# A change to a kernel

A Trainium2 kernel in raw Bass. Each change is traced through the code before it is run; then its result is given, and at the end why.

## The inputs

From the reference program:

~~~python
D_MODEL = 1024
BATCH = 1
SEQ = 2048
DEPTH = 1
DEC_BATCH = 8
DEC_SEQ = 8
PAST_LEN = 4096
PAGE_SIZE = 128
HEAD_DIM = 64
H_A = 4
H_B = 6
H_C = 6
D_A = H_A * HEAD_DIM
D_B = H_B * HEAD_DIM
D_C = H_C * HEAD_DIM
D_MIX = D_A + D_B + D_C
D_FF = 4 * D_MODEL
DILATIONS = ((128, 1), (512, 4), (2048, 16))
MAX_WINDOW = 2048
BLK = 128
MLSTM_CHUNK = 128
RMS_EPS = 1e-6
SB_BIAS_INIT = -8.0
PROJ_SIZES = (D_A, D_A, D_A, D_A, H_A, H_A, D_B, D_B, D_B, D_C, D_C, D_C)
PROJ_COLS = sum(PROJ_SIZES)
kernel_name = 'hymba_mlstm_dilated_stickbreaking_step'
_drawn_inputs = setup_inputs
def setup_inputs(seed: int = 0) -> dict:
    key = jax.random.key(seed)
    ks = jax.random.split(key, 24)
    nrm = jax.random.normal
    n_pages = PAST_LEN // PAGE_SIZE
    n_phys = (DEC_BATCH * n_pages * 5) // 4
    wb = min(MAX_WINDOW, PAST_LEN)
    page_table = jax.random.permutation(ks[9], n_phys)[:DEC_BATCH * n_pages]
    page_table = page_table.reshape(DEC_BATCH, n_pages).astype(jnp.int32)
    return {
        'x_prompt': nrm(ks[0], (BATCH, SEQ, D_MODEL), jnp.float32),
        'x_sample': nrm(ks[1], (DEC_BATCH, DEC_SEQ, D_MODEL), jnp.float32),
        'state_mlstm_c': 0.1 * nrm(ks[2], (DEPTH, DEC_BATCH, H_A, HEAD_DIM, HEAD_DIM), jnp.float32),
        'state_mlstm_n': 0.5 * nrm(ks[3], (DEPTH, DEC_BATCH, H_A, HEAD_DIM), jnp.float32),
        'state_mlstm_m': 0.5 * nrm(ks[4], (DEPTH, DEC_BATCH, H_A), jnp.float32),
        'cache_win_k': nrm(ks[5], (DEPTH, DEC_BATCH, wb, H_B, HEAD_DIM), jnp.float32),
        'cache_win_v': nrm(ks[6], (DEPTH, DEC_BATCH, wb, H_B, HEAD_DIM), jnp.float32),
        'cache_sb_k': nrm(ks[7], (DEPTH, n_phys, PAGE_SIZE, H_C, HEAD_DIM), jnp.float32),
        'cache_sb_v': nrm(ks[8], (DEPTH, n_phys, PAGE_SIZE, H_C, HEAD_DIM), jnp.float32),
        'page_table': page_table,
        'w_in': nrm(ks[10], (DEPTH, D_MODEL, PROJ_COLS), jnp.float32) * D_MODEL ** -0.5,
        'b_igate': 0.1 * nrm(ks[11], (DEPTH, H_A), jnp.float32),
        'b_fgate': 3.0 + 0.1 * nrm(ks[12], (DEPTH, H_A), jnp.float32),
        'b_sb': SB_BIAS_INIT + 0.1 * nrm(ks[21], (DEPTH, H_C), jnp.float32),
        'g_mlstm': 1.0 + 0.05 * nrm(ks[13], (DEPTH, D_A), jnp.float32),
        'w_out': nrm(ks[14], (DEPTH, D_MIX, D_MODEL), jnp.float32) * D_MIX ** -0.5,
        'g_pre_mix': 1.0 + 0.05 * nrm(ks[15], (DEPTH, D_MODEL), jnp.float32),
        'g_post_mix': 1.0 + 0.05 * nrm(ks[16], (DEPTH, D_MODEL), jnp.float32),
        'g_pre_mlp': 1.0 + 0.05 * nrm(ks[17], (DEPTH, D_MODEL), jnp.float32),
        'g_post_mlp': 1.0 + 0.05 * nrm(ks[18], (DEPTH, D_MODEL), jnp.float32),
        'w_up': nrm(ks[19], (DEPTH, D_MODEL, D_FF), jnp.float32) * D_MODEL ** -0.5,
        'w_down': nrm(ks[20], (DEPTH, D_FF, D_MODEL), jnp.float32) * D_FF ** -0.5,
    }
def setup_inputs(seed=0):
    import zlib
    import numpy as np
    out = dict(_drawn_inputs(seed))
    spreads = {}
    factors = {'b_sb': 8.0}
    for name, (base, spread) in spreads.items():
        noise = np.random.default_rng([zlib.crc32(name.encode()), seed]).standard_normal(out[name].shape)
        drawn = base * np.exp(spread * noise) if base else spread * noise
        out[name] = __import__('jax').numpy.asarray(drawn.astype(out[name].dtype))
    for name, factor in factors.items():
        out[name] = (out[name] * factor).astype(out[name].dtype)
    return out
~~~

## The kernel

This version passes the check below. Parts that the changes do not touch are left out, as marked.

~~~python
from contextlib import ExitStack
import concourse.bass as bass
from concourse import mybir
F32 = mybir.dt.float32
F32R = mybir.dt.float32r
I32 = mybir.dt.int32
ALU = mybir.AluOpType
ACT = mybir.ActivationFunctionType
AX = mybir.AxisListType
P = 128
D = 1024
KD = D // P
# ... lines 13 to 15 left out
SEQ = 2048
NT = SEQ // P
# ... lines 18 to 23 left out
PAGES, PAGE = 32, 128
# ... lines 25 to 46 left out
    def sb(self, name, shape, dt=F32):
        return self.ctx.enter_context(self.nc.sbuf_tensor(f"{self.phase}_{name}", shape, dt))
    def at(self, name, shape, place, dt=F32):
        n = 4
        for x in shape[1:]:
            n *= x
        tile = self.nc.alloc_sbuf_tensor_at(f"{self.phase}_{name}", shape, dt, offset=place[0])
        place[0] += -(-n // 32) * 32
        assert place[0] <= place[1]
        return tile
    def ps(self, name, shape):
        return self.ctx.enter_context(self.nc.psum_tensor(f"{self.phase}_{name}", shape, F32))
    def sem(self, name):
        self.sems.append(self.nc.alloc_semaphore(f"{self.phase}_{name}"))
        return self.sems[-1]
# ... lines 62 to 72 left out
def project_phase(nc, A, S, O, F):
    TILES = NT + 1
    WIDE = 3 * NC
    with ExitStack() as ctx:
        m = Mem(nc, ctx, "p1")
        WH, WL, first_free = [None, None], [None, None], []
# ... lines 79 to 83 left out
        WS = [m.sb(f"WS{i}", [P, WIDE]) for i in range(2)]
# ... lines 85 to 93 left out
        PT = [m.sb(f"PT{i}", [P, WIDE]) for i in range(2)]
# ... lines 95 to 192 left out
        h_out = [m.sem(f"h_out{i}") for i in range(3)]
# ... lines 194 to 210 left out
        RAW = PT + WS
# ... lines 212 to 314 left out
        def _(sp):
# ... lines 316 to 322 left out
            def tokens(t):
                if t >= 2:
                    sp.wait_ge(ss_ok, t - 1)
                if t < NT:
                    sp.dma_start(X[t % 2][:, :], A["x_prompt"][t * P:(t + 1) * P, :]).then_inc(x_in[t % 2], 16)
                    return
                for half in range(2):
                    sp.dma_start(X[t % 2][half * NS:(half + 1) * NS, :], A["x_sample"][:, :]).then_inc(x_in[t % 2], 16)
# ... lines 331 to 451 left out
        def _(act):
# ... lines 453 to 460 left out
            def high(t):
                act.wait_ge(turned, t + 1)
                if t >= 3:
                    act.wait_ge(mm_ok, 3 * (t - 2))
                    act.wait_ge(h_out[t % 3], 32 * (t // 3))
                for h in range(2):
                    ins = act.activation(HH[t % 3][:, 4 * h:4 * h + 4, :], HP[:, h, :].rearrange("p (k t) -> p k t", k=4), ACT.Copy)
                ins.then_inc(hi_ok, 1)
                if t == 0:
                    for k in range(2, KD):
                        scaled(k)
                act.activation(X[t % 2][:, :], X[t % 2][:, :], ACT.Square, accum_out=ss[:, t:t + 1]).then_inc(ss_ok, 1)
                act.wait_ge(ss_ok, t + 1)
                act.activation(ms[:, t:t + 1], ss[:, t:t + 1], ACT.Sqrt, scale=1.0 / D, bias=eps[:, :]).then_inc(ms_ok, 1)
# ... lines 475 to 547 left out
        def _(dve):
# ... lines 549 to 559 left out
            def low(t):
# ... lines 561 to 880 left out
class FirstPair:
    CH = 512
# ... lines 883 to 885 left out
        self.first = self.last - 8 * SEQ - 32
# ... lines 887 to 890 left out
    def load(self, eng, S, q):
        cols = slice(q * self.CH, (q + 1) * self.CH)
        eng.dma_start(self.Q[:, cols], S["qkT"][GC, :, cols]).then_inc(self.first_in[q], 16)
        eng.dma_start(self.K[:, cols], S["qkT"][GC + 3, :, cols]).then_inc(self.first_in[q], 16)
class FirstHead:
# ... lines 896 to 902 left out
    def load(self, eng, S):
        for dst, src in ((self.Q, S["qkT"][GB]), (self.K, S["qkT"][GB + 3])):
            for a in range(2):
                eng.dma_start(dst[a * HD:(a + 1) * HD, :], src[0:HD, 0:SEQ]).then_inc(self.qk_in, 16)
def stick_prompt_phase(nc, A, S, O, F, H):
    CH, QT_ = 512, 4
# ... lines 909 to 928 left out
    with ExitStack() as ctx:
# ... lines 930 to 937 left out
        T = [m.sb(f"T{i}", [P, CH]) for i in range(NT_)]
        m.sb("apart", [P, (F.last - nc.sbuf_base + 3) // 4])
# ... lines 940 to 997 left out
        def _(sp):
            def store(n):
                g, c = divmod(n, SEQ // CH)
                sp.wait_ge(y_ok, n + 1)
                sp.dma_start(S["yT"][g + 5:g + 6, :, c * CH:(c + 1) * CH].rearrange("a p t -> p (a t)"), YS[n % 2][:, :]).then_inc(y_out[n % 2], 16)
            def load(g):
                i = g % 2
                if g >= 2:
                    sp.wait_ge(av_ok, opening[4 * (g - 1)])
                sp.dma_start(Q[i][:, :], S["qkT"][g + GC:g + GC + 1, :, 0:SEQ].rearrange("a p t -> p (a t)")).then_inc(qkv_in[i], 16)
                sp.dma_start(K[i][:, :], S["qkT"][g + GC + 3:g + GC + 4, :, 0:SEQ].rearrange("a p t -> p (a t)")).then_inc(qkv_in[i], 16)
                sp.dma_start(V[i][:, :, :], O["p_sv"][:, g * P:(g + 1) * P].rearrange("(b p) n -> p b n", p=P)).then_inc(qkv_in[i], 16)
# ... lines 1010 to 1020 left out
        def _(act):
# ... lines 1022 to 1034 left out
            def evict(v, h):
# ... lines 1036 to 1039 left out
                act.activation(T[(2 * v + h) % NT_][:, a:CH], TP[h][:, a:CH], ACT.Copy).then_inc(ta_ok, 1)
# ... lines 1041 to 1057 left out
        def _(dve):
# ... lines 1059 to 1081 left out
            def evict(v, h):
# ... lines 1083 to 1086 left out
                dve.tensor_copy(T[(2 * v + h) % NT_][:, a:CH], TP[h][:, a:CH]).then_inc(tv_ok, 1)
# ... lines 1088 to 1146 left out
def dilated_prompt_phase(nc, A, S, O, T, H):
# ... lines 1148 to 1161 left out
    def tokens(x, b, u, first, n):
        if b == 0:
            return x[:, (u + first) * P:(u + first + n) * P]
        if b == 1:
            lo = (u // 4 + first) * P
            return x.rearrange("p (m f) -> p f m", f=4)[:, u % 4, lo:lo + n * P]
        return x.rearrange("p (m f) -> p f m", f=16)[:, u, :]
    def pieces(b, u):
# ... lines 1170 to 1185 left out
    with ExitStack() as ctx:
# ... lines 1187 to 1256 left out
        def _(sp):
            def load_qk(h):
# ... lines 1259 to 1261 left out
                for dst, src in ((Q[i], S["qkT"][GB + g]), (K[i], S["qkT"][GB + 3 + g])):
                    for a in range(2):
                        sp.dma_start(dst[a * HD:(a + 1) * HD, :], src[d, 0:SEQ]).then_inc(qk_in[i], 16)
# ... lines 1265 to 1297 left out
            for i in range(2):
                sp.wait_ge(H.y_out[i], 16 * 6)
# ... lines 1300 to 1361 left out
        def _(act):
# ... lines 1363 to 1376 left out
            def high(h, i):
                c = slice(i * 512, (i + 1) * 512)
                if h == 0 and i == 0:
                    act.wait_ge(H.qk_in, 64)
                elif i == 0:
                    act.wait_ge(qk_in[h % 3], 64 * (h // 3 + (h % 3 > 0)))
                    if h >= 2:
                        act.wait_ge(sa_ok, upto(h - 2, CY - 1))
                act.activation(QH[h % 2][:, c], Q[h % 3][:, c], ACT.Copy)
                act.activation(KH[h % 2][:, c], K[h % 3][:, c], ACT.Copy).then_inc(h_ok, 1)
# ... lines 1387 to 1545 left out
class SampleState:
# ... lines 1547 to 1550 left out
        self.first = place[0]
# ... lines 1552 to 1568 left out
    def load(self, eng, A, S):
        eng.dma_start(self.X[:, :], S["nat"][SEQ:SEQ + NS, KA:QB]).then_inc(self.loaded, 16)
        eng.dma_start(self.QT[:, :, :], S["qkT"][0:2, :, SEQ:SEQ + NS].rearrange("g p t -> p g t")).then_inc(self.loaded, 16)
        for h in range(2):
            half = slice(h * HD, (h + 1) * HD)
            eng.dma_start(self.KZ[half, h, :, :], S["qkT"][2:4, half, SEQ:SEQ + NS].rearrange("g p t -> p g t")).then_inc(self.loaded, 16)
        eng.dma_start(self.bias[:, 0:HA], row_bcast(A["b_igate"], NS)).then_inc(self.loaded, 16)
        eng.dma_start(self.bias[:, HA:2 * HA], row_bcast(A["b_fgate"], NS)).then_inc(self.loaded, 16)
        eng.dma_start(self.C0[0:HD, :, :, :], A["state_c"].rearrange("b h e d -> e b h d")).then_inc(self.loaded, 16)
        eng.dma_start(self.C0[HD:HD + 1, :, :, :], A["state_n"].rearrange("(a b) h d -> a b h d", a=1)).then_inc(self.loaded, 16)
        eng.dma_start(self.gm[:, :, :].rearrange("p h e -> p (h e)"), row_bcast(A["g_mlstm"], NS)).then_inc(self.loaded, 16)
        for q in range(DB):
            eng.dma_start(self.mr[q * DT:(q + 1) * DT, :], A["state_m"][q:q + 1, :].broadcast_to([DT, HA])).then_inc(self.loaded, 16)
# ... lines 1582 to 1622 left out
class CachedWindow:
# ... lines 1624 to 1641 left out
        self.first = nc.sbuf_base + 4 * DB * PAGES + 2 * 4 * PagedCache.NP * NC
# ... lines 1643 to 1662 left out
    def load(self, eng, b, dst, src, landed):
        i, seq = b % self.NK, src[b, :, :]
        far = seq[0:1536, :].rearrange("(n r) c -> n r c", r=16)[:, 0:8, :]
        eng.dma_start(dst[i][:, 0:4, :], far[0:64].rearrange("n (a j) c -> n a (j c)", a=2)).then_inc(landed[i], 16)
        eng.dma_start(dst[i][:, 4:6, :], far[64:96].rearrange("n (a j) c -> n a (j c)", a=4)).then_inc(landed[i], 16)
        eng.dma_start(dst[i][:, 6:self.TL, :], seq[1536:WIN, :].rearrange("(p j) c -> p j c", j=4)).then_inc(landed[i], 16)
# ... lines 1669 to 1678 left out
        m.sb("apart", [P, (W.end - nc.sbuf_base + 3) // 4])
# ... lines 1680 to 1918 left out
class PagedCache:
    NP, NG, EARLY = 8, 4, 4
# ... lines 1921 to 1933 left out
    def load(self, eng, dst, src, landed, pages, q):
        for r in range(self.NP):
            eng.dma_start(dst[q][:, r, :], src[bass.ds(pages[self.NP - 1 - r], 1), :, :].rearrange("a p c -> p (a c)")).then_inc(landed[q], 16)
# ... lines 1937 to 1951 left out
def dilated_sample_phase(nc, A, S, O, W, G):
    PAIRS, HT_, TL, HW = 3, 2 * DT, W.TL, 32
# ... lines 1954 to 1959 left out
    with ExitStack() as ctx:
# ... lines 1961 to 1963 left out
        m.sb("apart", [P, (W.end - nc.sbuf_base + 3) // 4])
# ... lines 1965 to 1968 left out
        PT = [m.sb(f"PT{i}", [P, TL + 1, R]) for i in range(2)]
# ... lines 1970 to 1988 left out
        def _(pool):
            pool.wait_ge(G.t_in, 16)
            for i, q in enumerate((3, 0, 1, 2)):
                pages = G.pages_of(mybir.EngineType.Pool, 0, q)
                pool.wait_ge(ok["av"], DB - G.EARLY + i + 1)
                G.load(pool, G.V, A["cache_sb_v"], G.v_in, pages, q)
        @block.sync
        def _(sp):
# ... lines 1997 to 2002 left out
            for i, q in enumerate((3, 0, 1, 2)):
                pages = G.pages_of(mybir.EngineType.SP, 0, q)
                sp.wait_ge(ok["kt_ps"], (DB - G.EARLY + i + 1) * NBANK)
# ... lines 2006 to 2180 left out
def stick_sample_phase(nc, A, S, O, W, G, E):
    NP, PAIRS, HT_ = G.NP, 3, 2 * DT
    NG, C = PAGES // NP, PAIRS * HT_
# ... lines 2184 to 2186 left out
    with ExitStack() as ctx:
# ... lines 2188 to 2199 left out
        EE = m.sb("E", [P, NP, C])
        L = [m.sb(f"L{i}", [P, NP, C]) for i in range(2)]
        SL = [m.sb(f"SL{i}", [P, NP + 1, C]) for i in range(2)]
        AR = m.sb("AR", [P, NP, C])
        T = [m.sb(f"T{i}", [P, NP, PAIRS, HW]) for i in range(2)]
        SI = m.sb("SI", [P, DB, C])
# ... lines 2206 to 2351 left out
        def _(dve):
# ... lines 2353 to 2396 left out
            dve.tensor_copy(BB[:, 1:NP, :], BB[:, 0:1, :].broadcast_to([P, NP - 1, C])).then_inc(bb_ok, 1)
# ... lines 2398 to 2413 left out
            for n in range(N):
# ... lines 2415 to 2428 left out
                src = SI[:, b, :] if q == 0 else SL[1 - s][:, NP, :]
                dve.tensor_copy(SL[s][:, 0, :], src).then_inc(s_ok, 1)
# ... lines 2431 to 2451 left out
        def _(pe):
# ... lines 2453 to 2546 left out
            values(N - 1)
# ... lines 2548 to 2554 stand in the diff
        self.mem = m = Mem(nc, ctx, "fc", kept=True)
        H, low, top = self.H, -(-nc.sbuf_base // 32) * 32, nc.sbuf_usable_end // 32 * 32
        self.TH, self.TL = [None] * 4, [None] * 4
        self.first = top - 8 * 7 * 4 * H
        split = [self.first, top]
        for kk in (3, 2, 1, 0):
            self.TL[kk] = m.at(f"TL{kk}", [P, 7, H], split, F32R)
            self.TH[kk] = m.at(f"TH{kk}", [P, 7, H], split, F32R)
# ... lines 2563 to 2570 stand in the diff
        self.raw_in, self.tt_ok, self.th_ok, self.tl_ok = (m.sem(x) for x in ("raw_in", "tt_ok", "th_ok", "tl_ok"))
        self.ahead = top - 12 * D
        early = [self.ahead, top]
        later = [low, low + 20 * D]
# ... lines 2575 to 2578 left out
        self.w_in = [m.sem(f"w_in{i}") for i in range(6)]
    def tokens(self, eng, S, t):
# ... lines 2581 to 2601 stand in the diff
        pool.tensor_tensor(C[1][:, :], b[3], C[0][:, :], ALU.subtract).then_inc(self.tt_ok, 1)
        pool.tensor_tensor(C[2][:, :], b[3], b[1], ALU.subtract).then_inc(self.tt_ok, 1)
        pool.wait_ge(self.tt_ok, 4 * kk + 2)
        pool.tensor_tensor(C[3][:, :], b[2], C[1][:, :], ALU.subtract).then_inc(self.tt_ok, 1)
    def high(self, act, kk):
# ... lines 2607 to 2630 stand in the diff
        ident = m.sb("ident", [P, P])
        Y = [m.sb("Y", [P, KD, P]), E.Y[1]]
        YH = [m.sb(f"YH{i}", [P, KD, P], F32R) for i in range(2)]
        YL = [m.sb(f"YL{i}", [P, KD, P], F32R) for i in range(2)]
        X = [m.sb(f"X{i}", [P, D]) for i in range(2)]
        X1 = [m.sb(f"X1{i}", [P, D]) for i in range(2)]
# ... lines 2637 to 2642 stand in the diff
        HP = m.ps("HP", [P, 2, 512])
        w_in = E.w_in + [m.sem(f"w_in{i}") for i in range(6, KD)]
# ... lines 2645 to 2651 left out
        yl_ok = m.sem("yl_ok")
# ... lines 2653 to 2661 left out
        x1_out, h_out = E.x1_out, E.h_out
        block = ctx.enter_context(nc.Block(no_gpsimd_drain=True))
        TILES = NT + 1
# ... lines 2665 to 2667 left out
        def _(sp):
            def load_w(k):
                sp.dma_start(W[k][:, :], A["w_out"][k * P:(k + 1) * P, :]).then_inc(w_in[k], 16)
            def load(t):
                s, cols = t % 2, slice(t * P, t * P + P)
                if t >= 2:
                    sp.wait_ge(yl_ok, t - 1)
                if t == NT:
                    sp.wait_ge(E.s_out, 32)
                sp.dma_start(Y[s][:, :, :], S["yT"][:, :, cols].rearrange("g p t -> p g t")).then_inc(y_in[s], 16)
# ... lines 2678 to 2693 left out
            for t in range(TILES):
                s = t % 2
                if t + 2 < TILES:
                    load(t + 2)
                    load_x(t + 2)
                sp.wait_ge(x1_ok, t + 1)
                sp.dma_start(S["x1"][t * P:t * P + P, :], X1[s][:, :]).then_inc(x1_out[s], 16)
                sp.wait_ge(h_ok, t + 1)
                sp.dma_start(S["hT"][:, :, t * P:t * P + P].rearrange("g p t -> p g t"), H[s][:, :, :]).then_inc(h_out[s], 16)
                if t == 6:
                    sp.wait_ge(wl_ok, 2 * KD)
                    sp.wait_ge(E.s_out, 32)
                    for i in range(2):
# ... lines 2707 to 2712 stand in the diff
        @block.gpsimd
        def _(pool):
            def high(t):
                s = t % 2
                if t == 0:
                    pool.wait_ge(E.y_in[0], 16)
                else:
                    pool.wait_ge(y_in[s], 16 * ((t + 1) // 2))
                if t >= 2:
                    pool.wait_ge(z_ok, t - 1)
                pool.tensor_copy(YH[s][:, :, :], y_tile(t)[:, :, :]).then_inc(yh_ok, 1)
            for t in range(TILES):
                high(t)
                if t == 0:
                    pool.memset(eps[:, :], EPS).then_inc(consts, 1)
                    pool.memset(ident[:, :], 0.0).then_inc(consts, 1)
                    pool.wait_ge(consts, 2)
                    pool.affine_select(out=ident[:, :], in_=ident[:, :], compare_op=ALU.not_equal, fill=1.0, base=0,
# ... lines 2731 to 2736 stand in the diff
                cols = slice(half * 512, half * 512 + 512)
                for k in range(KD):
# ... lines 2739 to 2741 left out
            for t in range(TILES):
                s = t % 2
                act.wait_ge(z_ok, t + 1)
                if t >= 2:
                    act.wait_ge(turned, t - 1)
# ... lines 2747 to 2752 stand in the diff
                act.activation(st[s][:, 4:5], st[s][:, 3:4], ACT.Sqrt, scale=1.0 / D, bias=eps[:, :]).then_inc(root_ok, 1)
                if t in (8, 11, 14):
                    E.high(act, (t - 8) // 3)
        @block.vector
        def _(dve):
            def low(t):
                s = t % 2
                dve.wait_ge(yh_ok, t + 1)
                dve.tensor_tensor(YL[s][:, :, :], y_tile(t)[:, :, :], YH[s][:, :, :].bitcast(F32), ALU.subtract).then_inc(yl_ok, 1)
            for half in range(2):
                cols = slice(half * 512, half * 512 + 512)
                for k in range(KD):
                    if half == 0 and k == 1:
                        low(0)
                    dve.wait_ge(wh_ok, half * KD + k + 1)
                    dve.tensor_tensor(WL[:, k, cols], W[k][:, cols], WH[:, k, cols].bitcast(F32), ALU.subtract).then_inc(wl_ok, 1)
            low(1)
            dve.wait_ge(g_in, 32)
            for t in range(TILES):
# ... lines 2772 to 2775 left out
                if t >= 2:
                    dve.wait_ge(x1_out[s], 16 * (t // 2))
# ... lines 2778 to 2780 left out
                dve.wait_ge(x_in[s], 16 * (t // 2 + 1) + (16 if t == NT else 0))
# ... lines 2782 to 2787 stand in the diff
                dve.tensor_scalar(XN[s][:, :], X1[s][:, :], st[s][:, 5:6], None, ALU.mult).then_inc(xn_ok, 1)
                if t in (8, 11, 14):
# ... lines 2790 to 2795 stand in the diff
                for h in range(2):
                    ins = dve.tensor_tensor(H[s][:, 4 * h:4 * h + 4, :], HP[:, h, :].rearrange("p (k t) -> p k t", k=4),
# ... lines 2798 to 2800 left out
        def _(pe):
            def project(t):
                s = t % 2
                pe.wait_ge(yl_ok, t + 1)
                if t >= 2:
                    pe.wait_ge(v_ok, t - 1)
                for h in range(2):
                    cols = slice(h * 512, h * 512 + 512)
                    for k in range(KD):
# ... lines 2810 to 2812 left out
                        pe.matmul(Z[s][:, h, :], YH[s][:, k, :], WL[:, k, cols], start=False, stop=False)
# ... lines 2814 to 2830 left out
def mlp_phase(nc, A, S, O, E):
    CH, H = 704, 352
    NCH = (SEQ + NS) // CH
    TILES = NT + 1
    PAIRS, GRP = KF // 2, 2
    NG = PAIRS // GRP
    RW, RB, AHEAD = 4, 3, 3
# ... lines 2838 to 2841 left out
    SUMS = ("S1", "S3", "S2", "S4")
    def prepared(c, kk):
        return 7 * (4 * c + kk - E.EARLY if c else kk - E.EARLY)
# ... lines 2845 to 2878 left out
    with ExitStack() as ctx:
# ... lines 2880 to 2882 left out
        m.sb("apart", [P, (E.low + 16 * D - nc.sbuf_base + 3) // 4])
# ... lines 2884 to 2886 left out
        RAW = [m.sb(f"RAW{i}", [P, 4, H]) for i in range(2)]
        SC = m.sb("SC", [P, 4, 4, P])
        WD = [m.sb(f"WD{i}", [P, 4, P]) for i in range(RB)]
        WH = [m.sb(f"WH{i}", [P, 4, P], F32R) for i in range(RW)]
        WL = [m.sb(f"WL{i}", [P, 4, P], F32R) for i in range(RW)]
        UH = [m.sb(f"UH{i}", [P, 2, CH], F32R) for i in range(3)]
        UL = [m.sb(f"UL{i}", [P, 2, CH], F32R) for i in range(3)]
        V = m.sb("V", [P, H])
        C = [m.sb(f"C{i}", [P, H]) for i in range(4)]
        acc = m.sb("acc", [P, KD, CH])
        st = [m.sb(f"st{i}", [P, 3]) for i in range(2)]
        assert nc.sbuf_base <= E.first
        UP = [m.ps(f"UP{i}", [P, 2, 512]) for i in range(2)]
        DP = [m.ps(f"DP{i}", [P, 2, 512]) for i in range(2)]
        consts = m.sem("consts")
        moved = m.sem("moved")
        wd_in = [m.sem(f"wd_in{i}") for i in range(RB)]
        h0_in = m.sem("h0_in")
        raw_in = [m.sem(f"raw_in{i}") for i in range(2)]
        x_in = m.sem("x_in")
        g_in = m.sem("g_in")
        tt_ok = m.sem("tt_ok")
        th_ok = m.sem("th_ok")
        tl_ok = m.sem("tl_ok")
# ... lines 2911 to 2933 left out
        def up_bank(i):
            return UP[i // 2][:, i % 2, 0:H]
        def down_bank(i):
            return DP[i % 4 // 2][:, i % 2, 0:H]
        def turned_tile(c, q):
            return DP[q % 2] if c < NCH - 1 or q % 4 < 2 else UP[q % 2]
        def piece(c, kk, b):
            if c == 0:
                return acc[:, kk + 4 * (b // 2), b % 2 * H:(b % 2 + 1) * H]
            return RAW[kk % 2][:, b, :]
        def x_tile(c, q):
            if c < NCH - 1:
                return RAW[0][:, :, :].rearrange("p a n -> p (a n)")[:, 0:D]
# ... lines 2947 to 2949 left out
        def work_tile(c, q):
            return RAW[1 - q % 2 if c == NCH - 1 else 1][:, :, :].rearrange("p a n -> p (a n)")[:, 0:D]
        def added_by_pool(c, q):
            return c == NCH - 1 and q % 2 == 0
        def added(eng, c, q):
# ... lines 2955 to 2957 left out
                eng.wait_ge(y_ok, c * TQ + (q + 1) // 2)
            else:
                eng.wait_ge(y_ok, c * TQ + q + 1)
        def pieces_in(eng, c, kk):
            if c == 0:
                eng.wait_ge(h0_in, 32)
            else:
                eng.wait_ge(raw_in[kk % 2], 32 * (2 * (c - 1) + kk // 2 + 1))
        def weight_block(w):
            kind, c, x, i = units[w]
            if kind == "D":
                return WD[down_block(c, x, i) % RB][:, :, :]
# ... lines 2970 to 2974 left out
        def weight_ready(eng, w):
# ... lines 2976 to 2979 left out
            elif LHS[i][0] == "S":
                eng.wait_ge(sc_ok, 4 * pair(c, x) + SUMS.index(LHS[i]) + 1)
# ... lines 2982 to 2987 left out
        def _(sp):
# ... lines 2989 to 2995 left out
            def down(d):
# ... lines 2997 to 3000 left out
                    sp.wait_ge(wl_ok, number["D", c0, r0 // KD, r0 % KD] + 1)
                sp.dma_start(WD[d % RB][:, :, :], A["w_down"][4 * g * P:(4 * g + 4) * P, j * P:(j + 1) * P].rearrange("(f p) n -> p f n", p=P)).then_inc(wd_in[d % RB], 16)
            def load_h(c, kk, landed):
                for half in range(2):
                    if c == 0:
                        to = acc[:, kk + 4 * half, :]
                    else:
                        to = RAW[kk % 2][:, 2 * half:2 * half + 2, :].rearrange("p a n -> p (a n)")
                    sp.dma_start(to, S["hT"][kk + 4 * half:kk + 4 * half + 1, :, c * CH:(c + 1) * CH].rearrange("a p t -> p (a t)")).then_inc(landed, 16)
            def load_x(c, q):
                rows = rows_of(c, q)
                sp.dma_start(x_tile(c, q)[0:rows, :], S["x1"][c * CH + q * P:c * CH + q * P + rows, :]).then_inc(x_in, 16)
            def store(c, q):
                added(sp, c, q)
                sp.dma_start(target(c, q), x_tile(c, q)[0:rows_of(c, q), :]).then_inc(y_out, 16)
            for kk in range(E.EARLY, 4):
                load_h(0, kk, h0_in)
            for d in range(RB):
                down(d)
            for kind, c, x in segs:
                if kind == "U" and x == 0 and c:
                    sp.wait_ge(tl_ok, prepared(c + 1, 0))
                    load_x(c - 1, 0)
                for i in range(7 if kind == "U" else KD):
                    if kind == "D":
# ... lines 3026 to 3028 left out
                        if x == NG - 1 and c + 1 < NCH and i in (2, 4):
                            kk = i // 2 + 1
                            sp.wait_ge(tl_ok, prepared(c + 1, kk - 1))
                            load_h(c + 1, kk, raw_in[kk % 2])
# ... lines 3033 to 3041 left out
                if kind == "U" and x == 10 and c == 0:
                    for s in range(2):
                        sp.wait_ge(E.x1_out[s], 16 * (TILES // 2 + (s < TILES % 2)))
                        sp.wait_ge(E.h_out[s], 16 * (TILES // 2 + (s < TILES % 2)))
# ... lines 3046 to 3057 left out
        def _(pool):
# ... lines 3059 to 3063 left out
            def tokens(c, kk):
                n, t = prepared(c, kk), prepared(c, kk) // 7 * 4
                pieces_in(pool, c, kk)
                b = [piece(c, kk, j) for j in range(4)]
                last = None
                for e, (out, x, y) in enumerate(((C[0], b[1], b[0]), (C[1], b[3], C[0][:, :]), (C[2], b[3], b[1]), (C[3], b[2], C[1][:, :]))):
                    if c and kk:
                        pool.wait_ge(tl_ok, n - 7 + e + 1)
                    elif c and e == 0:
                        pool.wait_ge(ul_ok, 4 * c * PAIRS)
                    if e == 1:
                        pool.wait_ge(tt_ok, t + 1)
                    if e == 3:
                        pool.wait_ge(tt_ok, t + 2)
                    pool.tensor_tensor(out[:, :], x, y, ALU.subtract).then_inc(tt_ok, 1)
            for kk in range(E.EARLY, 4):
                tokens(0, kk)
            for kind, c, x in segs:
                if kind == "D" and x == NG - 1 and c + 1 < NCH:
                    for kk in range(4):
                        tokens(c + 1, kk)
            pool.wait_ge(x_in, 16 * NCH * TQ)
# ... lines 3086 to 3091 left out
        def _(act):
            act.dma_start(g_post[:, :], row_bcast(A["g_post_mlp"], P)).then_inc(g_in, 16)
            def move(i):
                b, j = divmod(i, 8)
                rows = (WIN - DT) // 8
                for dst, src in (("s_wk", "cache_win_k"), ("s_wv", "cache_win_v")):
                    to = O[dst][b:b + 1, j * rows:(j + 1) * rows, :].rearrange("b (a w) c -> (b a) (w c)", w=5)
                    of = A[src][b:b + 1, j * rows + DT:(j + 1) * rows + DT, :].rearrange("b (a w) c -> (b a) (w c)", w=5)
                    act.dma_start(to, of).then_inc(moved, 16)
            def high(w):
                if w >= len(units):
                    return
                if w >= RW:
                    act.wait_ge(mm_ok, w - RW + 1)
                weight_ready(act, w)
                act.activation(WH[w % RW][:, :, :], weight_block(w), ACT.Copy).then_inc(wh_ok, 1)
            def tokens(c, kk, e):
                name = operands(c)[e]
                if c:
                    act.wait_ge(mm_ok, number["U", c - 1, PAIRS - 1, 6] + 1)
                if name[0] == "T":
                    i = int(name[1])
                    act.wait_ge(tt_ok, prepared(c, kk) // 7 * 4 + i)
                    src = C[i - 1][:, :]
                else:
                    pieces_in(act, c, kk)
                    src = piece(c, kk, {"B11": 0, "B21": 2, "B22": 3}[name])
                act.activation(TH[kk][:, RHS.index(name), :], src, ACT.Copy).then_inc(th_ok, 1)
            def hidden(c, p, k):
# ... lines 3121 to 3138 left out
                act.activation(UH[u % 3][:, f, n * H:(n + 1) * H], t, ACT.Copy).then_inc(uh_ok, 1)
# ... lines 3140 to 3144 left out
            def first_sum(c, g, j, n):
                i = ((c * NG + g) * KD + j) * 2 + n
                if n == 0:
# ... lines 3148 to 3156 stand in the diff
                t, rows = c * TQ + q, rows_of(c, q)
                act.wait_ge(turned, t + 1)
# ... lines 3159 to 3166 left out
                    act.wait_ge(consts, 3)
                act.activation(st[t % 2][0:rows, 1:2], st[t % 2][0:rows, 0:1], ACT.Sqrt, scale=1.0 / D,
                               bias=eps[0:rows, :]).then_inc(root_ok, 1)
            for w in range(AHEAD):
                high(w)
            for e in range(7):
                for kk in range(E.EARLY, 4):
                    tokens(0, kk, e)
            moves, before = 0, None
            for kind, c, x in segs:
                for i in range(7 if kind == "U" else KD):
                    w = number[kind, c, x, i]
                    high(w + AHEAD)
# ... lines 3180 to 3192 left out
                    else:
                        if x == NG - 1 and c + 1 < NCH:
                            for e in range(4) if i % 2 == 0 else range(4, 7):
                                tokens(c + 1, i // 2, e)
# ... lines 3197 to 3211 left out
        def _(dve):
            def sums(c, p, names):
                u = pair(c, p)
                raw = WU[u % 2]
                a = {f"A{j + 1}{k + 1}": raw[:, 4 * k:4 * k + 4, j * P:(j + 1) * P] for j in range(2) for k in range(2)}
                s = lambda i: SC[:, i - 1, :, :]
                dve.wait_ge(wu_in[u % 2], 16 * (u // 2 + 1))
                for name, x, y, op in (("S1", a["A21"], a["A22"], ALU.add), ("S3", a["A11"], a["A21"], ALU.subtract),
                                       ("S2", s(1), a["A11"], ALU.subtract), ("S4", a["A12"], s(2), ALU.subtract)):
                    if name not in names:
                        continue
                    if u:
                        dve.wait_ge(wl_ok, block(*divmod(u - 1, PAIRS), name) + 1)
                    if name == "S2":
                        dve.wait_ge(sc_ok, 4 * u + 1)
                    if name == "S4":
                        dve.wait_ge(sc_ok, 4 * u + 3)
                    dve.tensor_tensor(s(int(name[1])), x, y, op).then_inc(sc_ok, 1)
            def low(w):
# ... lines 3231 to 3233 left out
                dve.tensor_tensor(WL[w % RW][:, :, :], weight_block(w), WH[w % RW][:, :, :].bitcast(F32), ALU.subtract).then_inc(wl_ok, 1)
            def tokens(c, kk, e):
                name = operands(c)[e]
                dve.wait_ge(th_ok, prepared(c, kk) + e + 1)
                src = C[int(name[1]) - 1][:, :] if name[0] == "T" else piece(c, kk, {"B11": 0, "B21": 2, "B22": 3}[name])
                j = RHS.index(name)
                dve.tensor_tensor(TL[kk][:, j, :], src, TH[kk][:, j, :].bitcast(F32), ALU.subtract).then_inc(tl_ok, 1)
            def hidden(c, p, k):
# ... lines 3242 to 3245 left out
                dve.tensor_tensor(UL[u % 3][:, f, cols], C[2 * f + n][:, :], UH[u % 3][:, f, cols].bitcast(F32), ALU.subtract).then_inc(ul_ok, 1)
            def combine(c, p, i):
# ... lines 3248 to 3252 left out
                if i == 2:
                    dve.wait_ge(v_ok, 2 * u + 1)
                    dve.tensor_tensor(C[3][:, :], up_bank(2), V[:, :], ALU.add).then_inc(v_ok, 1)
                if i == 3:
                    dve.wait_ge(v_ok, 2 * u + 2)
                    dve.tensor_tensor(C[3][:, :], up_bank(3), C[3][:, :], ALU.add).then_inc(c_ok, 1)
                if i == 5:
                    dve.tensor_tensor(C[2][:, :], up_bank(2), V[:, :], ALU.add).then_inc(c_ok, 1)
                if i == 6:
                    dve.tensor_tensor(C[1][:, :], up_bank(3), V[:, :], ALU.add).then_inc(c_ok, 1)
            def later_sum(c, g, j, n):
# ... lines 3264 to 3269 left out
                a = acc[:, j, n * H:(n + 1) * H]
# ... lines 3271 to 3283 left out
                dve.tensor_tensor(x[0:rows, :], y[0:rows, :], x[0:rows, :], ALU.add).then_inc(y_ok, 1)
            low(0)
            sums(0, 0, SUMS[:3])
            for w in range(1, AHEAD):
                low(w)
            for e in range(7):
                for kk in range(E.EARLY, 4):
                    tokens(0, kk, e)
                if e == 3:
                    sums(0, 0, SUMS[3:])
            dve.wait_ge(g_in, 16)
            before = None
            for kind, c, x in segs:
                for i in range(7 if kind == "U" else KD):
                    w = number[kind, c, x, i]
                    low(w + AHEAD)
# ... lines 3300 to 3303 left out
                    if kind == "U":
                        if i in (2, 3, 4) and pair(c, x) + 1 < NCH * PAIRS:
                            sums(*divmod(pair(c, x) + 1, PAIRS), (SUMS[:2], SUMS[2:3], SUMS[3:])[i - 2])
# ... lines 3307 to 3325 left out
        def _(pe):
# ... lines 3327 to 3330 left out
            def up(c, p, i):
# ... lines 3332 to 3347 left out
                for kk in range(4):
                    if p == 0 and (c or kk >= E.EARLY):
                        pe.wait_ge(tl_ok, prepared(c, kk) + operands(c).index(RHS[i]) + 1)
# ... lines 3351 to 3392 left out
def build(nc, A, O):
    S = {name: nc.dram_tensor(f"scratch_{name}", shape, F32).ap() for name, shape in (
        ("nat", (TP, NATC)),
        ("xh", (NT + 1, P, D)),
        ("xl", (NT + 1, P, D)),
        ("qkT", (GROUPS, P, TP)),
        ("bm", (HB, 3, SEQ)),
# ... lines 3400 to 3403 left out
    with ExitStack() as whole:
        E = FirstChunk(nc, whole)
        with ExitStack() as ctx:
            F = FirstPair(nc, ctx)
            H = FirstHead(nc, whole)
            project_phase(nc, A, S, O, F)
            stick_prompt_phase(nc, A, S, O, F, H)
        with ExitStack() as ctx:
            with ExitStack() as inner:
                T = SampleState(nc, inner)
# ... lines 3414 to 3439 left out
def kernel(**inputs):
# ... lines 3441 to 3450 left out
    for name, shape, _ in _OUTS:
        O[name] = nc.dram_tensor(f"out_{name}", shape, F32, kind="ExternalOutput").ap()
# ... lines 3453 to 3455 left out
~~~

## The check

Each version is built for the chip and then run in the instruction-level simulator with its race detector on. The run must end, and the outputs must be finite and agree with the reference within bounds. A version can fail by a data race, a semaphore race, a deadlock, NaN or inf, wrong values, a read of memory that it has not written, or a refusal by the build. The simulator fills memory that was never written with NaN and refuses most reads of bytes that still belong to an earlier tile.

## Change 1, to the kernel above

~~~diff
--- before.py
+++ after.py
@@ -2548,7 +2548,7 @@
             pe.wait_ge(ar_ok, N)
             fold_out(DB - 1)
 class FirstChunk:
-    CH, H, EARLY = 704, 352, 3
+    CH, H, EARLY = 704, 352, 4
     RHS = ("B11", "T2", "T3", "T1", "B21", "T4", "B22")
     PREP = ("T1", "T2", "T3", "T4", "B11", "B21", "B22")
     def __init__(self, nc, ctx):
@@ -2563,8 +2563,11 @@
         self.low = low
         weights, pieces = [low, low + 16 * D], [low, low + 16 * D]
         self.WU = [m.at(f"WU{i}", [P, KD, 2 * P], weights) for i in range(2)]
-        self.RAW = m.at("RAW", [P, 4, H], pieces)
-        self.C = [m.at(f"C{i}", [P, H], pieces) for i in range(4)]
+        self.middle = low + 20 * D + 24 * H
+        behind, under = [low + 20 * D, self.middle], [low + 16 * D, low + 20 * D]
+        self.RAW = [m.at("RAW", [P, 4, H], pieces), m.at("RAW3", [P, 4, H], behind)]
+        self.C = [[m.at(f"C{i}", [P, H], pieces) for i in range(4)],
+                  [m.at(f"D{i}", [P, H], under if i < 2 else behind) for i in range(4)]]
         self.wu_in = [m.sem(f"wu_in{i}") for i in range(2)]
         self.x1_out = [m.sem(f"x1_out{i}") for i in range(2)]
         self.h_out = [m.sem(f"h_out{i}") for i in range(2)]
@@ -2581,21 +2584,21 @@
         eng.dma_start(self.Y[t][:, :, :], S["yT"][:, :, t * P:(t + 1) * P].rearrange("g p t -> p g t")).then_inc(self.y_in[t], 16)
     def weight(self, eng, A, k):
         eng.dma_start(self.W[k][:, :], A["w_out"][k * P:(k + 1) * P, :]).then_inc(self.w_in[k], 16)
-    def whole(self, name):
-        return self.RAW[:, {"B11": 0, "B21": 2, "B22": 3}[name], :]
+    def whole(self, kk, name):
+        return self.RAW[kk // 3][:, {"B11": 0, "B21": 2, "B22": 3}[name], :]
     def load(self, eng, S, kk):
-        if kk:
+        if kk in (1, 2):
             eng.wait_ge(self.tl_ok, 7 * kk)
         for half in range(2):
-            to = self.RAW[:, 2 * half:2 * half + 2, :].rearrange("p a n -> p (a n)")
+            to = self.RAW[kk // 3][:, 2 * half:2 * half + 2, :].rearrange("p a n -> p (a n)")
             eng.dma_start(to, S["hT"][kk + 4 * half:kk + 4 * half + 1, :, 0:self.CH].rearrange("a p t -> p (a t)")).then_inc(self.raw_in, 16)
     def weights(self, eng, A, u):
-        eng.wait_ge(self.tl_ok, 7 * self.EARLY)
+        eng.wait_ge(self.tl_ok, 7 * 3)
         eng.dma_start(self.WU[u][:, :, :], A["w_up"][:, 2 * u * P:(2 * u + 2) * P].rearrange("(k p) n -> p k n", p=P)).then_inc(self.wu_in[u], 16)
     def differences(self, pool, kk):
-        b, C = [self.RAW[:, j, :] for j in range(4)], self.C
+        b, C = [self.RAW[kk // 3][:, j, :] for j in range(4)], self.C[kk // 3]
         pool.wait_ge(self.raw_in, 32 * (kk + 1))
-        if kk:
+        if kk in (1, 2):
             pool.wait_ge(self.tl_ok, 7 * kk)
         pool.tensor_tensor(C[0][:, :], b[1], b[0], ALU.subtract).then_inc(self.tt_ok, 1)
         pool.wait_ge(self.tt_ok, 4 * kk + 1)
@@ -2607,24 +2610,23 @@
         for e, name in enumerate(self.PREP):
             if e < 4:
                 act.wait_ge(self.tt_ok, 4 * kk + e + 1)
-            src = self.C[e][:, :] if e < 4 else self.whole(name)
+            src = self.C[kk // 3][e][:, :] if e < 4 else self.whole(kk, name)
             act.activation(self.TH[kk][:, self.RHS.index(name), :], src, ACT.Copy).then_inc(self.th_ok, 1)
     def low_part(self, dve, kk, es):
         for e in es:
             name = self.PREP[e]
             j = self.RHS.index(name)
             dve.wait_ge(self.th_ok, 7 * kk + e + 1)
-            src = self.C[e][:, :] if e < 4 else self.whole(name)
+            src = self.C[kk // 3][e][:, :] if e < 4 else self.whole(kk, name)
             dve.tensor_tensor(self.TL[kk][:, j, :], src, self.TH[kk][:, j, :].bitcast(F32), ALU.subtract).then_inc(self.tl_ok, 1)
 def mix_out_phase(nc, A, S, O, E):
     with ExitStack() as ctx:
         m = Mem(nc, ctx, "p3")
         assert nc.sbuf_base <= E.low
         m.sb("level", [P, (E.low - nc.sbuf_base + 3) // 4 or 1])
-        m.sb("apart", [P, (E.low + 20 * D - nc.sbuf_base + 3) // 4])
+        m.sb("apart", [P, (E.middle - nc.sbuf_base + 3) // 4])
         W = E.W[:]
         WH = m.sb("WH", [P, KD, D], F32R)
-        WL = m.sb("WL", [P, KD, D], F32R)
         g_post = m.sb("g_post", [P, D])
         g_mlp = m.sb("g_mlp", [P, KD])
         eps = m.sb("eps", [P, 1])
@@ -2637,6 +2639,8 @@
         XN = [m.sb(f"XN{i}", [P, D]) for i in range(2)]
         H = [m.sb(f"H{i}", [P, KD, P]) for i in range(2)]
         st = [m.sb(f"st{i}", [P, 6]) for i in range(2)]
+        assert nc.sbuf_base <= E.first
+        WL = m.sb("WL", [P, KD, D], F32R)
         assert nc.sbuf_base <= E.first + 8 * 7 * E.H
         W += [m.sb(f"W{i}", [P, D]) for i in range(6, KD)]
         Z = [m.ps(f"Z{i}", [P, 2, 512]) for i in range(2)]
@@ -2707,6 +2711,8 @@
                         sp.wait_ge(h_out[i], 16 * 3)
                 if t in (6, 9, 12):
                     E.load(sp, S, (t - 6) // 3)
+                if t == 13:
+                    E.load(sp, S, 3)
                 if t == 15:
                     for u in range(2):
                         E.weights(sp, A, u)
@@ -2731,6 +2737,9 @@
                                        pattern=[[-1, P]], channel_multiplier=1).then_inc(consts, 1)
                 if t in (10, 13, 16):
                     E.differences(pool, (t - 10) // 3)
+                if t == 16:
+                    pool.wait_ge(yl_ok, 16)
+                    E.differences(pool, 3)
         @block.scalar
         def _(act):
             for half in range(2):
@@ -2747,6 +2756,8 @@
                 act.activation(XN[s][:, :], Z[s][:, :, :].rearrange("p a b -> p (a b)"), ACT.Square, accum_out=st[s][:, 0:1]).then_inc(sq_ok, 1)
                 act.wait_ge(sq_ok, 2 * t + 1)
                 act.activation(st[s][:, 1:2], st[s][:, 0:1], ACT.Sqrt, scale=1.0 / D, bias=eps[:, :]).then_inc(root_ok, 1)
+                if t == NT:
+                    E.high(act, 3)
                 act.wait_ge(x1_ok, t + 1)
                 act.activation(XN[s][:, :], X1[s][:, :], ACT.Square, accum_out=st[s][:, 3:4]).then_inc(sq_ok, 1)
                 act.wait_ge(sq_ok, 2 * t + 2)
@@ -2782,6 +2793,8 @@
                 dve.tensor_tensor(X1[s][:, :], X1[s][:, :], X[s][:, :], ALU.add).then_inc(x1_ok, 1)
                 if t + 2 < TILES:
                     low(t + 2)
+                if t == NT:
+                    E.low_part(dve, 3, range(3))
                 dve.wait_ge(root_ok, 2 * t + 2)
                 dve.reciprocal(st[s][:, 5:6], st[s][:, 4:5]).then_inc(rec_ok, 1)
                 dve.wait_ge(rec_ok, 2 * t + 2)
@@ -2790,6 +2803,8 @@
                     E.low_part(dve, (t - 8) // 3, range(4))
                 if t in (9, 12, 15):
                     E.low_part(dve, (t - 9) // 3, range(4, 7))
+                if t == NT:
+                    E.low_part(dve, 3, range(3, 7))
                 dve.wait_ge(turned, t + 1)
                 if t >= 2:
                     dve.wait_ge(h_out[s], 16 * (t // 2))
@@ -3148,9 +3163,7 @@
                     act.wait_ge(dn_ok, i // 2 + 1)
                 else:
                     act.wait_ge(mm_ok, number["D", c, g, j] + 1)
-                if c == 0:
-                    act.wait_ge(tl_ok, prepared(1, 0))
-                else:
+                if c:
                     act.wait_ge(turned, c * TQ)
                 act.activation(acc[:, j, n * H:(n + 1) * H], down_bank(i), ACT.Copy).then_inc(ev_a, 1)
             def square(c, q):
~~~

### Trace

1. The diff, hunk by hunk.
- `EARLY` goes from 3 to 4, so all four kk of chunk 0 are prepared in the mix phase.
- `self.middle = low + 20 * D + 24 * H` is new. `RAW` becomes a pair (the second is `RAW3`) and `C` becomes two sets (the second is D0 to D3).
- `whole`, `load`, `differences`, `high` and `low_part` index by `kk // 3`. The `tl_ok` guards now apply only to kk 1 and 2, and `weights` waits for 7 * 3.
- In `mix_out_phase`, `apart` ends at `E.middle`, and `WL` moves behind `st`, between two asserts.
- SP gets `E.load(sp, S, 3)` at t == 13. Pool gets a `yl_ok` wait and `differences(pool, 3)` at t == 16. ACT gets `high(act, 3)` at t == NT. DVE gets two `low_part` calls at t == NT.
- In the MLP phase, `first_sum` drops its `tl_ok` wait for c == 0.

2. Bytes of the new buffers. D = 1024 and H = 352, so one `[P, H]` row is 1408 B (44 times 32) and one `[P, 4, H]` row is 5632 B. The first set takes 5632 + 5632 = 11264 from `low`, inside 16384. D0 and D1 take 2816 from low + 16384, inside the 4096 of `under`. RAW3, D2 and D3 take 5632 + 2816 = 8448 = 24 * 352, which is exactly `behind`. The `at` assert holds.

3. Do D0 and D1 collide with something old? `later = [low, low + 20 * D]` holds five 4096 B tiles, and the lines that assign them are left out. Either early W tiles or `E.Y[1]` can sit at low + 16 D. The W tiles are last read before `wl_ok` reaches 2 * KD, on DVE, long before t = 16. For Y[1], the last odd tile is 15. Its DVE read is `low(15)`, the 16th `yl_ok`, and Pool waits for exactly that with `pool.wait_ge(yl_ok, 16)`. Pool's own `high(15)` read is covered too, because `low(15)` waits for `yh_ok` 16. The overlay closes on either placement.

4. WU loads at t == 15. They write low to low + 16384 after `tl_ok` reaches 21. The 21st increment is the last of kk = 2, at DVE t = 15. The kk = 3 increments come later on that same engine, so they cannot stand in for it. RAW3 and D0 to D3 lie outside the WU range.

5. WL over TL3 and TH3. `self.first` is top - 78848, and TL3 and TH3 fill its first 19712 B. WL takes 8 * 1024 * 4 = 32768 B and may reach E.first + 19712. Is TH3 written while PE still reads WL? ACT reaches `E.high(act, 3)` only after `act.wait_ge(z_ok, t + 1)` with t = 16, which is 17 projected tiles. The line that increments `z_ok` is left out, but its use before the read of Z shows that it marks a finished projection. DVE writes TL3 only after `th_ok` 22 and up, which follows from ACT. W6 and W7 end at most 8192 B further on, in TL2, under the same bound as before. The absolute space total cannot be formed from the printed lines, though the growth is 8448 B.

6. Does the new order deadlock? Pool at t = 16 runs `differences(2)` and then, after `yl_ok` 16, `differences(3)`. `low(15)` is issued at DVE t = 13, ahead of DVE's wait on kk = 2 at t = 14. ACT at t = 14 waits for `tt_ok` 9 to 12 from Pool t = 16. Pool's `high(16)` needs `z_ok` 15 and the Y load of tile 16, which SP issues at t = 14 after `yl_ok` 15. SP's load 3 at t = 13 carries no wait. At t = 16 ACT runs all seven copies of kk = 3 without needing DVE in between, and DVE has already been given `root_ok` for its first half. No cycle appears.

7. The `raw_in` counts. Each `load` raises `raw_in` by 2 * 16 = 32, and `differences` waits for 32 * (kk + 1).
- Load 0 is at SP t = 6. Load 1 is at t = 9 behind `tl_ok` 7, which means load 0 has been consumed. Load 2 is at t = 12 behind `tl_ok` 14, which means load 1 has been consumed and `raw_in` is 64.
- Load 3 is at t = 13. The guard is now `if kk in (1, 2):`, so kk = 3 waits for nothing of its own.

Is load 2 known to have landed when load 3 is issued? Between them SP does `load(15)`, `load_x(15)`, `sp.wait_ge(x1_ok, 14)`, the x1 store, `sp.wait_ge(h_ok, 14)` and the h store. None of these depends on `raw_in`. The first wait on load 2 is Pool's `pool.wait_ge(self.raw_in, 32 * (kk + 1))` with kk = 2, a wait for 96, at Pool t = 16.

8. What can meet that 96? `raw_in` starts from 64, and four DMAs of 16 each may be in flight: two into RAW for kk = 2 and two into RAW3 for kk = 3. The two of load 3 alone give 64 + 32 = 96, as does any mix of partial counts from the four. The Trainium skill, "DMA: Bandwidth & Descriptors", says that completion is not FIFO per issuing engine, and that with two in-flight DMAs on one semaphore a wait can pass before the earlier has landed. Both loads coming from SP therefore gives no order.

9. Could another edge save it? Pool's `high(16)` waits for `z_ok` 15 and for `y_in[0]`, which come from other DMAs and from PE. `differences(2)` also waits for `tl_ok` 14, which precedes load 2. Neither orders load 2's completion. Load 3 is issued upstream of Pool's wait: tile 16's Y load comes at SP t = 14, after load 3. So at Pool's wait load 3 is always already issued. The 96 is ambiguous on every schedule. The reads of RAW in `differences(2)`, and the ACT copies of B11, B21 and B22, then lack an edge from their DMA writes as a consequence. The other waits hold: 128 for kk = 3 is the total, and 32 and 64 are fenced by the guards on loads 1 and 2.

10. Source data of load 3. Columns 0 to 703 of hT come from tiles 0 to 5, whose stores are confirmed at t == 6 by `sp.wait_ge(h_out[i], 16 * 3)`. For even tiles, DVE had itself waited for 48 before tile 6's H was written, so that wait is unambiguous. This contrasts with step 8.

11. MLP phase with EARLY = 4. `prepared(1, 0)` is 7 * (4 + 0 - 4) = 0, so the loops over `range(E.EARLY, 4)` are empty and `h0_in` is unused. The removed ACT wait would have been for 0. No chunk-0 piece remains in `acc`, so nothing is lost. `up` waits only when c is nonzero, and chunk 0's tiles come from the previous block.

12. Weighing. Space, overlays, the WL overlap and progress appear sound. The one fault is on `raw_in`: load 3's increments can satisfy the wait meant for load 2. With timings in the usual order the values would be right, so the race detector is what should report it, as a semaphore whose wait different increments can meet. An unordered data access is the weaker second reading. The forecast is a semaphore race.

Verdict before the run: it fails with a semaphore race (chance of passing: 7 in 100).

### Result

The version failed with a data race.

~~~text
RaceCondition: Single-core race (core 0)
WRITE(p4_V) without proper synchronization with prior op READ(p3_X10) that updates fc_x1_out0 to 144, but this WRITE only waited on fc_x1_out0 >= 128. The prior op is SDMA packets on HWDGE queue of SP (qSPDynamicHW) engines 0,1,2,3,4,5,6,7,8,9,10,11,12,13,14,15 (#915 on engine 0).
Prior Instruction I-26220 :  SP DMACopy wait:S[p3_x1_ok]>=17 out=[dt.float32@scratch_x1_set+2097152:[[1024, 128], [1, 1024]]] in=[dt.float32@p3_X10_set:[[1024, 128], [1, 1024]]] queue=qSPDynamicHW mode=Copy oob_is_err=True cce_op=AluOpType.bypass single_packet=False ant_dge_precooked=True  update:S[fc_x1_out0]+=16
Current Instruction I-28726 : ACT Activation wait:S[p4_mm_ok]>=1 out=[dt.float32@p4_V_set:[[352, 128], [1, 352]]] in=[dt.float32@p4_UP0_set:[[1024, 128], [1, 352]], 0, 1, 0] func=ActivationFunctionType.Copy  update:S[p4_p1_ok]++1
~~~

## Trying a fix

The message pairs ACT's first V write with SP's store of tile 16 from X1[0]. Even tiles make nine stores, 144; the write inherits only 128, DVE's x1_out wait at t = 16. Moving WL behind st, against 24 * H added by E.middle, lowers X1 and H by 24320 bytes. X1[0] starts at low + 95040, likely beneath V, C or UL; H lies beneath acc. The only printed full waits are SP's at x == 10. Dropping load_h(0, 3) and the tl_ok wait removed a likely edge protecting acc. ACT and DVE need the final x1_out and h_out counts before their main loops, because both write there; SP draining the stores earlier would hold back its own loads. Steps 7 to 9 also leave load 3 able to satisfy raw_in 96, so it needs load 2 landed.

~~~diff
--- before.py
+++ after.py
@@ -2590,4 +2590,6 @@
         if kk in (1, 2):
             eng.wait_ge(self.tl_ok, 7 * kk)
+        if kk == 3:
+            eng.wait_ge(self.raw_in, 32 * kk)
         for half in range(2):
             to = self.RAW[kk // 3][:, 2 * half:2 * half + 2, :].rearrange("p a n -> p (a n)")
@@ -3186,4 +3188,7 @@
                 for kk in range(E.EARLY, 4):
                     tokens(0, kk, e)
+            for s in range(2):
+                act.wait_ge(E.x1_out[s], 16 * (TILES // 2 + (s < TILES % 2)))
+                act.wait_ge(E.h_out[s], 16 * (TILES // 2 + (s < TILES % 2)))
             moves, before = 0, None
             for kind, c, x in segs:
@@ -3306,4 +3311,7 @@
                     sums(0, 0, SUMS[3:])
             dve.wait_ge(g_in, 16)
+            for s in range(2):
+                dve.wait_ge(E.x1_out[s], 16 * (TILES // 2 + (s < TILES % 2)))
+                dve.wait_ge(E.h_out[s], 16 * (TILES // 2 + (s < TILES % 2)))
             before = None
             for kind, c, x in segs:
~~~

The totals are 144 for s = 0 and 128 for s = 1, so no missing store can be replaced by another. Both engines wait before writing V, C, UL, UH or acc. Load 3 follows all 96 counted increments. Every awaited DMA is already issued, so no cycle appears, and no space is added. The remaining risk is a left-out write by another engine, or a second overlap that this message hid; a pass is likely. Chance of passing: 84 in 100.

The patched version passed the check.

The run confirms that the fault is gone under the checker; the patched version was not run on a chip. The two engine waits cure it. They give up overlap of the last stores with the segment loops. SP could wait for the same totals after its last p3 store instead, provided that the end of the p3 block holds the other engines for SP, which the printed lines do not show. Neither the DVE waits nor the `raw_in` guard was tested alone, so neither is proven necessary. The message names the overlap of V with X1[0]; the other overlaps rest on a guess at left-out tile sizes.

## Why change 1 failed

The deciding rule, from the Trainium skill's page "DMA: Bandwidth & Descriptors", is that a DMA's own semaphore shows it finished only at the full count. An overwrite of its source may instead follow a later DMA on the same rings, since a later packet's write comes after an earlier packet's read. With the left-out sizes assumed below, no outgoing store read the bytes beneath V and `C` before the change, so neither needed either order. `acc` was likely covered by the `tl_ok` wait in `first_sum`. Before the change PE's first product also waited for kk = 3's `tl_ok`, which lies behind `h0_in` and so behind loads that SP issued after its last p3 stores. That chain would have ordered V's first write as well, and with `EARLY` = 4 it is gone. On a chip V could overwrite x1 rows still being stored (not run).

The trace in hindsight. Step 5 went wrong. It checked `WL` against TL3 and TH3 and W6 and W7 against TL2, and for the rest noted only that "the growth is 8448 B". It never asked what moving `WL` did to the tiles laid out after its old place, and step 12 called the overlays sound. With about 4.6 KB assumed for the left-out tiles, V and `C` lay over `YH` and the first bytes of `YL` before the change, and `X1[0]` lay under `acc`. Step 11's "nothing is lost" was false: it looked only at chunk 0's pieces, not at which p4 tiles cover the sources of p3's last stores, nor at the order that `load_h(0, 3)` gave.

The suspicion of steps 7 to 9 was not what the failing run reported: the checker went past that wait and stopped in the MLP phase. Step 12's forecast that the race detector should report it was therefore wrong. Load 3's increments are not ordered after Pool's wait for 96, so the count alone, with no other edge, does not show that load 2 has landed. Step 9 passed over another edge, though. Pool's `high(16)` first waits for the full count of tile 16's Y load, which SP issued after load 3. Each engine's increment for that load lands only after that engine's earlier writes. If the loads are spread over the same 16 engines, load 2 has then landed before Pool reads `RAW`, and the hazard is not shown to be real. In the patched version SP waits for 96 before load 3, so the count is unambiguous without that edge.

To carry over. When a change moves or removes a tile in a stacked allocation, recompute the addresses of every tile behind it and match them with the next phase's tiles. For each one that is the source of a last DMA store, find what orders the store's read before the first overwrite, for example a wait for its full count, or a wait for a later DMA that covers the same rings. When a change drops a load or a wait, ask which earlier reads it had ordered.
